# A change to a kernel

A Trainium2 kernel in Tile. Each change is traced through the code before it is run; then its result is given, and at the end why.

## The inputs

From the reference program:

~~~python
D_MODEL = 1024
BATCH = 1
SEQ = 256
DEPTH = 2
N_EVEN = (DEPTH + 1) // 2
N_ODD = DEPTH // 2
HEAD_DIM = 64
CONV_W = 3
A_W = D_MODEL // 2
B_W = D_MODEL - A_W
POOL_WINDOWS = (2, 4, 8, 16)
N_POOL = len(POOL_WINDOWS)
POOL_G = B_W // N_POOL
EV_IN_W = 3 * A_W + B_W
MIX_W = A_W + B_W
H_FOX = D_MODEL // (2 * HEAD_DIM)
H_MOBA = D_MODEL // (2 * HEAD_DIM)
H_ATT = H_FOX + H_MOBA
ATT_W = H_ATT * HEAD_DIM
OD_IN_W = 3 * ATT_W + H_FOX
ATTN_SCALE = HEAD_DIM ** -0.5
FOX_Q_BLOCK = 128
MOBA_BLOCK = 256
MOBA_TOPK = 3
MOBA_Q_CHUNK = 32
T5_BUCKETS = 32
T5_MAX_DIST = 128
FORGET_BIAS_INIT = 2.0
D_FF = 2816
RMS_EPS = 1e-6
kernel_name = "hybrid_conv_pool_fox_moba_trunk"
_drawn_inputs = setup_inputs
def setup_inputs(seed: int = 0) -> dict:
    key = jax.random.key(seed)
    ks = jax.random.split(key, 17)
    f32 = jnp.float32
    def nrm(k, shape, scale):
        return jax.random.normal(k, shape, f32) * scale
    out_scale = (2 * DEPTH) ** -0.5
    return {
        "x": nrm(ks[0], (BATCH, SEQ, D_MODEL), 1.0),
        "mix_norm_g": 1.0 + nrm(ks[1], (DEPTH, D_MODEL), 0.05),
        "ffn_norm_g": 1.0 + nrm(ks[2], (DEPTH, D_MODEL), 0.05),
        "final_norm_g": 1.0 + nrm(ks[3], (D_MODEL,), 0.05),
        "ev_w_in": nrm(ks[4], (N_EVEN, D_MODEL, EV_IN_W), D_MODEL ** -0.5),
        "ev_conv_w": nrm(ks[5], (N_EVEN, CONV_W, A_W), CONV_W ** -0.5),
        "ev_pool_w": nrm(ks[6], (N_EVEN, N_POOL, POOL_G, POOL_G), POOL_G ** -0.5),
        "ev_pool_scale": 1.0 + nrm(ks[7], (N_EVEN, B_W), 0.1),
        "ev_w_out": nrm(ks[8], (N_EVEN, MIX_W, D_MODEL), MIX_W ** -0.5 * out_scale),
        "od_w_in": nrm(ks[9], (N_ODD, D_MODEL, OD_IN_W), D_MODEL ** -0.5),
        "od_b_f": FORGET_BIAS_INIT + nrm(ks[10], (N_ODD, H_FOX), 0.5),
        "od_w_out": nrm(ks[11], (N_ODD, ATT_W, D_MODEL), ATT_W ** -0.5 * out_scale),
        "rel_bias": nrm(ks[12], (T5_BUCKETS, H_MOBA), 0.5),
        "ffn_w_in": nrm(ks[13], (DEPTH, D_MODEL, 2 * D_FF), D_MODEL ** -0.5),
        "ffn_conv_w": nrm(ks[14], (DEPTH, CONV_W, D_FF), CONV_W ** -0.5),
        "ffn_conv_b": nrm(ks[15], (DEPTH, D_FF), 0.02),
        "ffn_w_out": nrm(ks[16], (DEPTH, D_FF, D_MODEL), D_FF ** -0.5 * out_scale),
    }
def setup_inputs(seed=0):
    import zlib
    import numpy as np
    out = dict(_drawn_inputs(seed))
    spreads = {}
    factors = {'od_b_f': 20.175, 'ffn_conv_b': 7.556}
    for name, (base, spread) in spreads.items():
        noise = np.random.default_rng([zlib.crc32(name.encode()), seed]).standard_normal(out[name].shape)
        drawn = base * np.exp(spread * noise) if base else spread * noise
        out[name] = jnp.asarray(drawn.astype(out[name].dtype))
    for name, factor in factors.items():
        out[name] = (out[name] * factor).astype(out[name].dtype)
    return out
~~~

## The kernel

This version passes the check below.

~~~python
import math
from contextlib import ExitStack
import numpy as np
import concourse.bass as bass
import concourse.tile as tile
from concourse import mybir
from concourse.masks import make_identity
from concourse._compat import with_exitstack
F32 = mybir.dt.float32
F32R = mybir.dt.float32r
AF = mybir.ActivationFunctionType
ALU = mybir.AluOpType
PSUM = bass.MemoryType.PSUM
DRAM = bass.MemoryType.DRAM
P = 128
T = 256
D = 1024
NK = D // P
DFF = 2816
NF = DFF // P
NG = 4
GROUPS = (0, 2, 3, 1)
WINDOWS = (2, 4, 8, 16)
PAD = 16
NH = 8
NPAIR = 8
HD = 64
EPS = 1e-6
BIG = 1e30
LAG = 4
PRIO = 200
ORDERED = {mybir.EngineType.PE}
WARM = 4
BLK = 1024
STAGED = 8
SPLIT = 7
LOOK = 6
TAIL = 3
LEAD = 8
FIRST = LEAD + T + 512
V_MIX, V_FFN, V_FIN, V_EC, V_PS, V_FC, V_FB = 0, 16, 32, 40, 52, 56, 188
V_N = 232
@with_exitstack
def trunk(ctx, tc, a, out):
    nc = tc.nc
    pool = lambda name, bufs, **k: ctx.enter_context(tc.tile_pool(name=name, bufs=bufs, **k))
    ctx.enter_context(tc.manual_schedule(engines=ORDERED))
    const = pool("const", 1)
    stg = pool("stg", STAGED)
    wgt = pool("wgt", SPLIT)
    hgp = pool("hgp", 1)
    nrm = pool("nrm", 2)
    drp = pool("drp", 1, space=DRAM)
    psA = pool("psA", 4, space=PSUM)
    psB = pool("psB", 4, space=PSUM)
    order = [4, 5, 6, 7, 0, 1, 2, 3]
    ffn_steps = []
    for f in range(NF):
        ffn_steps.append(("in", f))
        if f >= LAG:
            ffn_steps.append(("out", f - LAG))
    last_steps = ffn_steps + [("out", f) for f in range(NF - LAG, NF - TAIL)]
    ffn_steps += [("out", f) for f in range(NF - LAG, NF - 2)]
    blocks = []
    def block(key, src):
        blocks.append((key, src))
    def even_in_blocks(j, kinds="xy"):
        for kind in kinds:
            for q in range(2):
                block(("e" + kind, j, q), a["ev_in"][GROUPS[j], "xy".index(kind), :, q * BLK:(q + 1) * BLK])
    def even_out_block(j):
        block(("eo", j), a["ev_out"][GROUPS[j % NG] + j // NG * NG])
    even_in_blocks(1)
    even_in_blocks(2)
    even_out_block(0)
    even_in_blocks(3, "x")
    even_out_block(NG)
    even_in_blocks(3, "y")
    for j in range(1, NG):
        even_out_block(j)
        even_out_block(j + NG)
    def ffn_blocks(l):
        steps, n = ((ffn_steps, 2), (last_steps, TAIL))[l]
        for kind, f in steps:
            if kind == "in":
                block(("fu", l, f), a["ff_in"][l, f, :, :BLK])
                block(("fg", l, f), a["ff_in"][l, f, :, BLK:])
            else:
                block(("fo", l, f), a["ff_out"][l, f])
        for f in range(NF - n, NF):
            block(("fo", l, f), a["ff_out"][l, f])
    ffn_blocks(0)
    def value_blocks(n):
        for q in range(4):
            block(("v", n, q), a["od_v"][n, :, q * BLK:(q + 1) * BLK])
    def query_key_blocks(p):
        block(("q", p), a["od_qk"][p, :, :BLK])
        block(("k", p), a["od_qk"][p, :, BLK:])
    value_blocks(0)
    query_key_blocks(order[0])
    value_blocks(1)
    for p in order[1:]:
        query_key_blocks(p)
    for p in order:
        block(("oo", p), a["od_out"][p])
    ffn_blocks(1)
    done = {}
    state = {"next": 0, "used": -1}
    def block_tiles(i):
        return (stg.tile([P, BLK], F32, tag="st", name=f"st{i}"),
                wgt.tile([P, BLK], F32R, tag="hi", name=f"hi{i}"),
                wgt.tile([P, BLK], F32R, tag="lo", name=f"lo{i}"))
    def cut(st, hi, lo, s, e):
        nc.scalar.copy(hi[:, s:e], st[:, s:e])
        nc.vector.tensor_sub(lo[:, s:e], st[:, s:e], hi.bitcast(F32)[:, s:e])
    def emit_block(i):
        key, src = blocks[i]
        st, hi, lo = block_tiles(i)
        piece = 512 if i < 2 else BLK
        for s in range(0, BLK, piece):
            nc.sync.dma_start(st[:, s:s + piece], src[:, s:s + piece])
            cut(st, hi, lo, s, s + piece)
        done[key] = (hi, lo)
    def small_block(pool_, src, name):
        cols = src.shape[-1]
        st = pool_.tile([P, cols], F32, name=name + "s")
        hi = pool_.tile([P, cols], F32R, name=name + "h")
        lo = pool_.tile([P, cols], F32R, name=name + "l")
        nc.sync.dma_start(st, src)
        cut(st, hi, lo, 0, cols)
        return hi, lo
    def ahead(n=LOOK):
        while state["next"] < min(state["used"] + 1 + n, len(blocks)):
            emit_block(state["next"])
            state["next"] += 1
    def weights(key):
        state["used"] = max(state["used"], place[key])
        ahead(0)
        return done.pop(key)
    place = {b[0]: i for i, b in enumerate(blocks)}
    dummy = const.tile([P, T], F32, name="dummy")
    nc.vector.memset(dummy, 0.0)
    pw_ = psA.tile([P, 512], F32, tag="ps", name="pwarm")
    for _ in range(WARM):
        nc.tensor.matmul(pw_[:, :T], dummy[:, :P], dummy, start=True, stop=True)
    vec = const.tile([P, V_N], F32, name="vec")
    ident = const.tile([P, P], F32, name="ident")
    make_identity(nc, ident)
    ones = const.tile([P, 1], F32, name="ones")
    nc.vector.memset(ones, 1.0)
    mhalf = const.tile([P, 2], F32, name="mhalf")
    nc.vector.memset(mhalf, -0.5)
    h = const.tile([P, NK, T], F32, name="h")
    def col(i):
        return vec[:, i:i + 1]
    def new_hg():
        t = hgp.tile([P, NK, 2, T], F32R, tag="hg", name="hg")
        return t[:, :, 0, :], t[:, :, 1, :], t
    def scaled_h(hg, b, g0):
        for k in (2 * b, 2 * b + 1):
            scaled_chunk(hg, k, g0)
    def scaled_chunk(hg, k, g0):
        g = col(g0 + k)
        nc.scalar.activation(hg[0][:, k, :], h[:, k, :], AF.Copy, scale=g)
        nc.vector.scalar_tensor_tensor(hg[1][:, k, :], h[:, k, :], g, hg[0].bitcast(F32)[:, k, :],
                                       op0=ALU.mult, op1=ALU.subtract)
    hg = new_hg()
    warm = const.tile([P, 1], F32, name="warm")
    nc.scalar.activation(warm, ones, AF.Square)
    class Stats:
        def __init__(self):
            self.sum = None
        def feed(self, b, h=h):
            sq = nrm.tile([P, 2, T], F32, tag="sq", name="sq")
            nc.scalar.activation(sq, h[:, 2 * b:2 * b + 2, :], AF.Square)
            if self.sum is None:
                self.sum = sq
            else:
                s = nrm.tile([P, 2, T], F32, tag="sqs", name="sqs")
                nc.gpsimd.tensor_add(s, self.sum, sq)
                self.sum = s
        def columns(self, ps):
            tot = nrm.tile([P, T], F32, tag="tot", name="tot", bufs=1)
            nc.gpsimd.tensor_add(tot, self.sum[:, 0, :], self.sum[:, 1, :])
            self.p = ps.tile([P, 512], F32, tag="ps", name="pst")
            for i in range(2):
                nc.tensor.matmul(self.p[:, i:i + 1], tot[:, i * P:(i + 1) * P], ones, start=True, stop=True)
            self.rcol = rstd(self.p)
            return self.rcol
        def rows(self):
            for i in range(2):
                nc.tensor.transpose(self.p[:, 256 + i * P:256 + (i + 1) * P],
                                    self.rcol[:, i:i + 1].to_broadcast([P, P]), ident)
            rrow = nrm.tile([P, T], F32, tag="rrow", name="rrow")
            nc.scalar.copy(rrow, self.p[:, 256:512])
            return rrow
    def rstd(p):
        var = nrm.tile([P, 2], F32, tag="var", name="var")
        nc.vector.tensor_scalar(var, p[:, 0:2], 1.0 / D, EPS, op0=ALU.mult, op1=ALU.add)
        rcol = nrm.tile([P, 2], F32, tag="rcol", name="rcol")
        nc.gpsimd.tensor_tensor(rcol, var, mhalf, op=ALU.pow)
        return rcol
    fs = ExitStack()
    fst = fs.enter_context(tc.tile_pool(name="fst", bufs=1))
    first = fst.tile([P, NK, FIRST], F32, name="first")
    w0h, w0l = ([wgt.tile([P, 2, 512], F32R, tag=t, name=f"{t}{m}_0") for m in range(4)] for t in ("hi", "lo"))
    x0 = first[:, :, LEAD:LEAD + T]
    w0 = first[:, :, LEAD + T:]
    resid = {"t": x0}
    rc = const.tile([P, PAD], F32, name="rc")
    for k in range(NK):
        for s, e in ((0, LEAD + T), (LEAD + T, FIRST)) if k == 0 else ((0, FIRST),):
            nc.sync.dma_start(first[:, k, s:e], a["first"][k, :, s:e])
    st = Stats()
    with tc.manual_schedule(engines={mybir.EngineType.Activation, mybir.EngineType.DVE}):
        for k in range(NK):
            g = first[:, k, 0:1]
            nc.scalar.activation(hg[0][:, k, :], x0[:, k, :], AF.Copy, scale=g)
            wh, wl = (t[k // 2][:, k % 2, :] for t in (w0h, w0l))
            if k == 0:
                nc.vector.tensor_copy(wh, w0[:, k, :])
            else:
                nc.scalar.copy(wh, w0[:, k, :])
            nc.vector.scalar_tensor_tensor(hg[1][:, k, :], x0[:, k, :], g, hg[0].bitcast(F32)[:, k, :],
                                           op0=ALU.mult, op1=ALU.subtract)
            nc.vector.tensor_sub(wl, w0[:, k, :], w0h[k // 2].bitcast(F32)[:, k % 2, :])
        for b in range(4):
            st.feed(b, x0)
    ahead(6)
    nc.sync.dma_start(vec, a["vec"])
    nc.sync.dma_start(rc, a["rcnt"])
    def mm3(o, wh, wl, xh, xl, start, stop, skip=False):
        nc.tensor.matmul(o, wh, xh, start=start, stop=False, skip_group_check=skip)
        nc.tensor.matmul(o, wh, xl, start=False, stop=False, skip_group_check=skip)
        nc.tensor.matmul(o, wl, xh, start=False, stop=stop, skip_group_check=skip)
    def in_chunk(o, w, hg, between=None):
        for k in range(NK):
            if k == NK // 2 and between is not None:
                between()
            s = k * P
            mm3(o, w[0][:, s:s + P], w[1][:, s:s + P], hg[0][:, k, :], hg[1][:, k, :], k == 0, k == NK - 1)
    def in_pair(z, at, hg, between=None):
        for k in range(NK):
            if k == NK // 2 and between is not None:
                between()
            for c in range(2):
                wh, wl = at(k, c)
                mm3(z[:, c, :], wh, wl, hg[0][:, k, :], hg[1][:, k, :], k == 0 and c == 0, k == NK - 1, skip=True)
    def in_halves(z, w, k, x, first=False, last=False):
        wh, wl = (t[:, k * P:(k + 1) * P] for t in w)
        nc.tensor.matmul(z, wh, x[:, k], start=first, stop=False, skip_group_check=True)
        nc.tensor.matmul(z[:, 1, :], wl, x[:, k, 0, :], start=False, stop=last, skip_group_check=True)
    def split(pool_, src, scale, name, bufs=None, between=None):
        kw = {} if bufs is None else {"bufs": bufs}
        hi = pool_.tile([P, T], F32R, tag=name + "h", name=name + "h", **kw)
        lo = pool_.tile([P, T], F32R, tag=name + "l", name=name + "l", **kw)
        if scale is None:
            nc.scalar.copy(hi, src)
        else:
            nc.scalar.activation(hi, src, AF.Copy, scale=scale)
        if between is not None:
            between()
        if scale is None:
            nc.vector.tensor_sub(lo, src, hi.bitcast(F32))
        else:
            nc.vector.scalar_tensor_tensor(lo, src, scale, hi.bitcast(F32), op0=ALU.mult, op1=ALU.subtract)
        return hi, lo
    class Acc:
        def __init__(self, ps):
            self.t = [ps.tile([P, 2, T], F32, tag="ps", name=f"acc{b}") for b in range(4)]
            self.first = [True] * NK
        def add(self, dc, w, y, last):
            o = self.t[dc // 2][:, dc % 2, :]
            s = dc * P
            mm3(o, w[0][:, s:s + P], w[1][:, s:s + P], y[0], y[1],
                self.first[dc] and dc % 2 == 0, last, skip=True)
            self.first[dc] = False
        def add_all(self, w, y):
            for dc in range(NK):
                self.add(dc, w, y, False)
    class TokenAcc:
        def __init__(self, ps):
            self.t = [[ps.tile([P, 512], F32, tag="ps", name=f"ta{i}{n}") for n in range(2)] for i in range(2)]
            for k in range(NK):
                for i in range(2):
                    nc.tensor.matmul(self.t[i][k // 4][:, (k % 4) * P:(k % 4 + 1) * P], h[:, k, i * P:(i + 1) * P],
                                     ident, is_transpose=True, start=k % 4 == 0, stop=False, skip_group_check=True)
        def add(self, i, n, w, y, last):
            s = slice(n * 512, (n + 1) * 512)
            yh, yl = (x[:, i * P:(i + 1) * P] for x in y)
            mm3(self.t[i][n], yh, yl, w[0][:, s], w[1][:, s], False, last, skip=True)
        def add_all(self, w, y):
            for i in range(2):
                for n in range(2):
                    self.add(i, n, w, y, False)
    def close(acc, tail, b, between=None):
        for dc in (2 * b, 2 * b + 1):
            if dc % 2 and between is not None:
                between()
            for i, (w, y) in enumerate(tail):
                acc.add(dc, w, y, i == len(tail) - 1)
        c = slice(2 * b, 2 * b + 2)
        nc.vector.tensor_add(h[:, c, :], acc.t[b], resid["t"][:, c, :])
    def boundary(acc, tail, g0):
        st = Stats()
        hg = new_hg()
        with tc.high_priority(offset=PRIO):
            for b in range(4):
                close(acc, tail, b)
                scaled_h(hg, b, g0)
        for b in range(4):
            st.feed(b)
        ahead()
        return st, hg
    def conv_a(t, u, w0, bias=None):
        if bias is None:
            nc.scalar.activation(t, u, AF.Copy, scale=col(w0 + 2))
        else:
            nc.scalar.activation(t, u, AF.Identity, scale=col(w0 + 2), bias=bias)
    def conv_b(t, u, w0):
        nc.vector.scalar_tensor_tensor(t[:, 1:], u[:, :T - 1], col(w0 + 1), t[:, 1:], op0=ALU.mult, op1=ALU.add)
        nc.vector.scalar_tensor_tensor(t[:, 2:], u[:, :T - 2], col(w0), t[:, 2:], op0=ALU.mult, op1=ALU.add)
    with tc.tile_pool(name="ev", bufs=2) as ev, tc.tile_pool(name="evc", bufs=1) as evc:
        n_lv = sum(i + 2 for i in range(NG))
        lv = evc.tile([P, n_lv, PAD + T], F32, name="lv")
        nc.gpsimd.memset(lv[:, :, 0:PAD], 0.0)
        ya, yb, pooled = {}, {}, {}
        def pool_sums(j, z):
            j = GROUPS[j]
            at = sum(i + 2 for i in range(j))
            nc.vector.tensor_mul(lv[:, at, PAD:], z, rrow)
            for i in range(j + 1):
                s = 1 << i
                nc.gpsimd.tensor_add(lv[:, at + i + 1, PAD:], lv[:, at + i, PAD:], lv[:, at + i, PAD - s:PAD + T - s])
        def pool_less(j):
            j = GROUPS[j]
            at = sum(i + 2 for i in range(j))
            us, cur = lv[:, at, PAD:], at + j + 1
            w = WINDOWS[j]
            pp = ev.tile([P, T], F32, tag="pp", name="pp")
            nc.vector.scalar_tensor_tensor(pp[:, w - 1:], lv[:, cur, PAD + w - 1:], 1.0 / w, us[:, w - 1:],
                                           op0=ALU.mult, op1=ALU.subtract)
            nc.vector.tensor_mul(pp[:, :w - 1], lv[:, cur, PAD:PAD + w - 1], rc[:, :w - 1])
            nc.vector.tensor_sub(pp[:, :w - 1], pp[:, :w - 1], us[:, :w - 1])
            pooled[GROUPS.index(j)] = split(ev, pp, None, "pp_", bufs=3)
        def pool_map(j):
            zp = psA.tile([P, 2, T], F32, tag="ps", name="zp")
            ph = pooled.pop(j)
            g = GROUPS[j]
            mm3(zp[:, 0, :], pwb[0][:, g * P:(g + 1) * P], pwb[1][:, g * P:(g + 1) * P], ph[0], ph[1], True, True)
            yb[j] = split(ev, zp[:, 0, :], col(V_PS + g), "yb", bufs=4)
        def conv_half(j, zx, zy):
            cv = ev.tile([P, T], F32, tag="cv", name="cv")
            nc.vector.tensor_mul(cv, zx[:, 1, :], rrow2)
            nc.vector.tensor_mul(cv, zy[:, 0, :], cv)
            t = ev.tile([P, T], F32, tag="t", name="t")
            conv_a(t, cv, V_EC + 3 * GROUPS[j])
            gb = ev.tile([P, T], F32, tag="gb", name="gb")
            nc.vector.tensor_mul(gb, zy[:, 1, :], rrow)
            conv_b(t, cv, V_EC + 3 * GROUPS[j])
            y = ev.tile([P, T], F32, tag="y", name="y")
            nc.vector.tensor_mul(y, t, gb)
            ya[j] = split(ev, y, None, "ya", bufs=4)
        def even_add(j):
            acc.add_all(weights(("eo", j)), ya[j] if j < NG else yb[j - NG])
            ahead()
        rows_box = []
        def even_in(kind, j, between=None):
            z = (psB if j == 1 else psA).tile([P, 2, T], F32, tag="ps", name="z" + kind)
            w = [weights(("e" + kind, j, q)) for q in range(2)]
            def at(k, c):
                b = (k % 4) * 256 + c * P
                return w[k // 4][0][:, b:b + P], w[k // 4][1][:, b:b + P]
            in_pair(z, at, hg, between)
            return z
        zx0, zy0 = (psA.tile([P, 2, T], F32, tag="ps", name="z" + kind) for kind in "xy")
        for k in range(NK):
            products = [(w, x, c) for c in range(4) for w, x in ((w0h, 0), (w0h, 1), (w0l, 0))]
            if k == 0:
                products = [(w, x, c) for w, x in ((w0h, 0), (w0h, 1), (w0l, 0)) for c in range(4)]
            for n, (w, x, c) in enumerate(products):
                nc.tensor.matmul((zx0, zy0)[c // 2][:, c % 2, :], w[k // 2][:, k % 2, c * P:(c + 1) * P], hg[x][:, k, :],
                                 start=k == 0 and w is w0h and x == 0 and c % 2 == 0,
                                 stop=k == NK - 1 and w is w0l, skip_group_check=True)
        pwb = small_block(evc, a["ev_pw"], "pw")
        zx = even_in("x", 1)
        st.columns(psB)
        zy = even_in("y", 1, lambda: rows_box.append(st.rows()))
        rrow = rows_box[0]
        rrow2 = evc.tile([P, T], F32, name="rrow2")
        nc.vector.tensor_mul(rrow2, rrow, rrow)
        pool_sums(0, zx0[:, 0, :])
        conv_half(0, zx0, zy0)
        pool_less(0)
        pool_sums(1, zx[:, 0, :])
        ahead()
        conv_half(1, zx, zy)
        pool_less(1)
        ahead()
        zx = even_in("x", 2)
        pool_sums(2, zx[:, 0, :])
        ahead()
        zy = even_in("y", 2)
        conv_half(2, zx, zy)
        pool_less(2)
        pool_map(0)
        acc = Acc(psB)
        ahead()
        even_add(0)
        pool_map(1)
        zx = even_in("x", 3)
        pool_sums(3, zx[:, 0, :])
        ahead()
        even_add(NG)
        pool_map(2)
        zy = even_in("y", 3)
        conv_half(3, zx, zy)
        pool_less(3)
        ahead()
        even_add(1)
        even_add(NG + 1)
        pool_map(3)
        even_add(2)
        even_add(NG + 2)
        tail = [(weights(("eo", NG - 1)), ya[NG - 1]), (weights(("eo", 2 * NG - 1)), yb[NG - 1])]
        st, hg = boundary(acc, tail, V_FFN)
    resid["t"] = h
    fs.close()
    def ffn(l, st, hg, ps_z, ps_acc, kind_acc, end, aside=None):
        with tc.tile_pool(name=f"ff{l}", bufs=2) as fp:
            acc = None
            ready = {}
            rrow = None
            early = []
            def new_z():
                return [ps_z.tile([P, 2, T], F32, tag="ps", name=f"z{c}") for c in "ug"]
            def added(z):
                zs = fp.tile([P, 2, T], F32, tag="zs", name="zs", bufs=3)
                zb = fp.tile([P, 2, T], F32, tag="zb", name="zb")
                for c in range(2):
                    nc.scalar.copy(zb[:, c, :], z[c][:, 1, :])
                    nc.vector.tensor_add(zs[:, c, :], z[c][:, 0, :], zb[:, c, :])
                return zs
            def gate(f, zs):
                nc.vector.tensor_mul(zs, zs, rrow[:, None, :].to_broadcast([P, 2, T]))
                t = fp.tile([P, T], F32, tag="t", name="t")
                conv_a(t, zs[:, 0, :], V_FC + (l * NF + f) * 3, bias=col(V_FB + l * NF + f))
                conv_b(t, zs[:, 0, :], V_FC + (l * NF + f) * 3)
                s = fp.tile([P, T], F32, tag="s", name="s")
                nc.scalar.activation(s, t, AF.Silu)
                y = fp.tile([P, T], F32, tag="y", name="y")
                nc.vector.tensor_mul(y, s, zs[:, 1, :])
                ready[f] = split(fp, y, None, "y_", bufs=LAG + 2)
            steps, n = ((ffn_steps, 2), (last_steps, TAIL))[l]
            for kind, f in steps:
                if kind == "out":
                    if acc is None:
                        acc = kind_acc(ps_acc)
                    acc.add_all(weights(("fo", l, f)), ready.pop(f))
                    ahead()
                    continue
                wu, wg = weights(("fu", l, f)), weights(("fg", l, f))
                z = new_z()
                if f == 0:
                    for k in range(NK):
                        for c in range(2):
                            in_halves(z[c], (wu, wg)[c], k, hg[2], k == 0, k == NK - 1)
                    early = added(z)
                    ahead()
                    continue
                for c in range(2):
                    for k in range(NK):
                        in_halves(z[c], (wu, wg)[c], k, hg[2], k == 0, k == NK - 1)
                    if f == 1 and c == 0:
                        st.columns(ps_acc)
                    if f == 2 and c == 0:
                        rrow = st.rows()
                        for b in range(2):
                            gate(b, (early, zs)[b])
                zs = added(z)
                if f >= 2:
                    gate(f, zs)
                ahead()
                if aside is not None and f == 2:
                    aside(ps_acc)
            tail = [(weights(("fo", l, k)), ready.pop(k)) for k in range(NF - n, NF)]
            return end(acc, tail)
    rowd = drp.tile([NH, 384], F32, name="rowd")
    def t5_rows(ps):
        relb = const.tile([32, NH], F32, name="relb")
        nc.gpsimd.dma_start(relb, a["rel_bias"])
        hot = nrm.tile([P, T], F32, tag="tot", name="hot", bufs=1)
        nc.gpsimd.dma_start(hot[:32, :], a["hot"])
        prow = ps.tile([P, 512], F32, tag="ps", name="prow")
        nc.tensor.matmul(prow[:NH, :T], relb, hot[:32, :], start=True, stop=True)
        row = nrm.tile([P, 2, T], F32, tag="sq", name="row")
        row = row.rearrange("p a b -> p (a b)")[:NH, :384]
        nc.gpsimd.memset(row[:, :P - 1], BIG)
        nc.vector.tensor_copy(row[:, P - 1:383], prow[:NH, :T])
        nc.gpsimd.memset(row[:, 383:], BIG)
        nc.gpsimd.dma_start(rowd, row)
    st, hg = ffn(0, st, hg, psA, psB, Acc, lambda acc, tail: boundary(acc, tail, V_MIX + NK), t5_rows)
    with tc.tile_pool(name="od", bufs=2) as od, tc.tile_pool(name="odc", bufs=1) as odc:
        bf = odc.tile([NH, 1], F32, name="bf")
        nc.gpsimd.dma_start(bf, a["od_b_f"])
        va = [odc.tile([P, D], F32, name=f"va{i}") for i in range(2)]
        def values(n):
            pv = [psA.tile([P, 512], F32, tag="ps", name=f"pv{i}") for i in range(2)]
            for q in range(4):
                w = weights(("v", n, q))
                for kk in range(2):
                    k = q * 2 + kk
                    for i in range(2):
                        xh, xl = (x[:, k, i * P:(i + 1) * P] for x in hg[:2])
                        wh, wl = (x[:, kk * 512:(kk + 1) * 512] for x in w)
                        nc.tensor.matmul(pv[i], xh, wh, start=k == 0, stop=False)
                        nc.tensor.matmul(pv[i], xh, wl, start=False, stop=False)
                        nc.tensor.matmul(pv[i], xl, wh, start=False, stop=k == NK - 1)
                    if n == 0 and k == 6:
                        st.columns(psA)
                ahead()
            for i in range(2):
                nc.scalar.activation(va[i][:, n * 512:(n + 1) * 512], pv[i], AF.Copy, scale=st.rcol[:, i:i + 1])
        values(0)
        wf = small_block(odc, a["od_f"], "wf")
        pf = psA.tile([P, 512], F32, tag="ps", name="pf")
        for k in range(NK):
            mm3(pf[:NH, :T], wf[0][:, k * NH:(k + 1) * NH], wf[1][:, k * NH:(k + 1) * NH],
                hg[0][:, k, :], hg[1][:, k, :], k == 0, k == NK - 1)
        rrow = st.rows()
        rq = odc.tile([P, T], F32, name="rq")
        nc.vector.tensor_scalar(rq, rrow, -(HD ** -0.5), None, op0=ALU.mult)
        xg = odc.tile([NH, T], F32, name="xg")
        nc.vector.tensor_mul(xg, pf[:NH, :T], rrow[:NH, :])
        nc.vector.tensor_scalar(xg, xg, bf, None, op0=ALU.add)
        ab = odc.tile([NH, T], F32, name="ab")
        nc.vector.scalar_tensor_tensor(ab, xg, -1.0, xg, op0=ALU.mult, op1=ALU.max)
        nc.scalar.activation(ab, ab, AF.Exp, scale=-1.0)
        nc.scalar.activation(ab, ab, AF.Ln, bias=1.0)
        fc = odc.tile([NH, 2, P + T], F32, name="fc")
        nc.gpsimd.memset(fc[:, :, :P], 0.0)
        nc.vector.scalar_tensor_tensor(fc[:, 0, P:], xg, 0.0, ab, op0=ALU.min, op1=ALU.subtract)
        cur = 0
        for i in range(8):
            s = 1 << i
            nc.gpsimd.tensor_add(fc[:, 1 - cur, P:], fc[:, cur, P:], fc[:, cur, P - s:P + T - s])
            cur = 1 - cur
        fd = drp.tile([NH, T], F32, name="fd")
        nc.gpsimd.dma_start(fd, fc[:, cur, P:])
        fq = odc.tile([P, 2 * NH], F32, name="fq")
        def f_columns():
            pq = psA.tile([P, 512], F32, tag="ps", name="pq")
            for i in range(2):
                nc.tensor.transpose(pq[:, i * NH:(i + 1) * NH], fc[:, cur, P + i * P:P + (i + 1) * P],
                                    ident[:NH, :NH])
            nc.vector.tensor_copy(fq, pq[:, :2 * NH])
        def pair_bias(p):
            b = od.tile([P, 2, T], F32, tag="bias", name="bias", bufs=3)
            if p < 4:
                s = fd[:, :]
                src = bass.AP(tensor=s.tensor, offset=s.offset + 2 * p * T, ap=[[0, P], [T, 2], [1, T]])
            else:
                s = rowd[:, :]
                src = bass.AP(tensor=s.tensor, offset=s.offset + (2 * p - NH) * 384, ap=[[1, P], [384, 2], [1, T]])
            nc.gpsimd.dma_start(b, src)
            return b
        def fox_bias(hh, fbh):
            nb = od.tile([P, 384], F32, tag="nb", name="nb")
            nc.gpsimd.tensor_scalar(nb[:, :T], fbh, fq[:, NH + hh:NH + hh + 1], None, op0=ALU.subtract)
            nc.gpsimd.tensor_scalar(nb[:, T:], fbh[:, :P], fq[:, hh:hh + 1], None, op0=ALU.subtract)
            nc.gpsimd.affine_select(nb[:, P:].rearrange("p (a b) -> p a b", a=2),
                                    nb[:, P:].rearrange("p (a b) -> p a b", a=2),
                                    pattern=[[0, 2], [-1, P]], compare_op=ALU.is_ge, fill=BIG, base=0,
                                    channel_multiplier=1)
            return nb[:, :T], nb[:, T:]
        def bias_of(p):
            b = pair_bias(p)
            if p < 4:
                return [fox_bias(2 * p + s, b[:, s, :]) for s in range(2)]
            return [(b[:, s, ::-1], b[:, s, P - 1::-1]) for s in range(2)]
        def scores(qs, ks, bias):
            pr2 = []
            sums = []
            ps = [psB.tile([P, 512], F32, tag="ps", name=f"ps_s{s}") for s in range(2)]
            for q, e in ((slice(P, T), slice(0, T)), (slice(0, P), slice(T, T + P))):
                for n, (x, y) in enumerate(((0, 0), (0, 1), (1, 0))):
                    for s in range(2):
                        r = slice(s * HD, (s + 1) * HD)
                        nc.tensor.matmul(ps[s][:, e], qs[x][r, q], ks[y][r, :e.stop - e.start], start=n == 0, stop=n == 2)
            for s in range(2):
                n1, n0 = bias[s]
                lg = od.tile([P, 384], F32, tag="lg", name="lg")
                mx = od.tile([P, 2], F32, tag="mx", name="mx")
                nc.vector.tensor_tensor_reduce(lg[:, :T], ps[s][:, :T], n1, 1.0, 3e38, op0=ALU.add, op1=ALU.min,
                                               accum_out=mx[:, 0:1])
                nc.vector.tensor_tensor_reduce(lg[:, T:], ps[s][:, T:T + P], n0, 1.0, 3e38, op0=ALU.add, op1=ALU.min,
                                               accum_out=mx[:, 1:2])
                sm = od.tile([P, 2], F32, tag="sm", name="sm")
                pr = od.tile([P, 384], F32, tag="pr", name="pr", bufs=4)
                nc.scalar.activation(pr[:, :T], lg[:, :T], AF.Exp, scale=-1.0, bias=mx[:, 0:1], accum_out=sm[:, 0:1])
                nc.scalar.activation(pr[:, T:], lg[:, T:], AF.Exp, scale=-1.0, bias=mx[:, 1:2], accum_out=sm[:, 1:2])
                sums.append(sm)
                pr2.append(pr)
            for sm, pr in zip(sums, pr2):
                rs = od.tile([P, 2], F32, tag="rs", name="rs")
                nc.vector.reciprocal(rs, sm)
                nc.vector.tensor_scalar(pr[:, :T], pr[:, :T], rs[:, 0:1], None, op0=ALU.mult)
                nc.vector.tensor_scalar(pr[:, T:], pr[:, T:], rs[:, 1:2], None, op0=ALU.mult)
            return pr2
        def turn(pr2):
            out2 = []
            for pr in pr2:
                pt = psB.tile([P, 512], F32, tag="ps", name="ps_t")
                nc.tensor.transpose(pt[:, 0:P], pr[:, T:], ident)
                nc.tensor.transpose(pt[:, P:2 * P], pr[:, 0:P], ident)
                nc.tensor.transpose(pt[:, 2 * P:3 * P], pr[:, P:2 * P], ident)
                ptb = od.tile([P, 384], F32, tag="ptb", name="ptb")
                nc.scalar.copy(ptb, pt[:, :384])
                out2.append(ptb)
            return out2
        def mix(p, ptbs):
            po = psB.tile([P, 512], F32, tag="ps", name="po")
            for s, ptb in enumerate(ptbs):
                hh = 2 * p + s
                o = po[s * HD:(s + 1) * HD]
                nc.tensor.matmul(o[:, :T], va[0][:, hh * HD:(hh + 1) * HD], ptb[:, :T], start=True, stop=False)
                nc.tensor.matmul(o[:, P:T], va[1][:, hh * HD:(hh + 1) * HD], ptb[:, T:], start=False, stop=True)
            ready[p] = split(od, po[:, :T], None, "yo", bufs=8)
        ready = {}
        def queries(p, between=None):
            z = psA.tile([P, 512], F32, tag="ps", name="zq")
            in_chunk(z[:, :T], weights(("q", p)), hg, between)
            qf = od.tile([P, T], F32, tag="qf", name="qf")
            nc.vector.tensor_mul(qf, z[:, :T], rq)
            ahead()
            return split(od, qf, None, "qs")
        def keys(p, between=None):
            z = psA.tile([P, 512], F32, tag="ps", name="zk")
            in_chunk(z[:, :T], weights(("k", p)), hg, between)
            kf = od.tile([P, T], F32, tag="kf", name="kf")
            nc.vector.tensor_mul(kf, z[:, :T], rrow)
            ahead()
            return split(od, kf, None, "ks")
        qs, ks, pr, pb, turned = {}, {}, {}, {}, {}
        def score(i):
            pr[i] = scores(qs.pop(i), ks.pop(i), pb.pop(i))
        def turn_at(i):
            if i >= 0:
                turned[i] = turn(pr.pop(i))
        def mix_at(i):
            if i >= 0:
                mix(order[i], turned.pop(i))
        for i, p in enumerate(order):
            pb[i] = bias_of(p)
            qs[i] = queries(p, lambda: turn_at(i - 2))
            if i >= 1:
                score(i - 1)
            ks[i] = keys(p, lambda: mix_at(i - 2))
            if i == 0:
                values(1)
            if i == 2:
                f_columns()
        acc = Acc(psA)
        def odd_add(i):
            acc.add_all(weights(("oo", order[i])), ready[order[i]])
        odd_add(0)
        turn_at(NPAIR - 2)
        score(NPAIR - 1)
        odd_add(1)
        mix_at(NPAIR - 2)
        odd_add(2)
        turn_at(NPAIR - 1)
        odd_add(3)
        mix_at(NPAIR - 1)
        odd_add(4)
        odd_add(5)
        tail = [(weights(("oo", p)), ready[p]) for p in order[-2:]]
        st, hg = boundary(acc, tail, V_FFN + NK)
    def final(acc, tail):
        with tc.tile_pool(name="fin", bufs=1) as fin:
            gb = fin.tile([P, D], F32, name="gb")
            gsrc = a["gfin"]
            nc.gpsimd.dma_start(gb, bass.AP(tensor=gsrc.tensor, offset=gsrc.offset, ap=[[0, P], [1, D]]))
            sums = fin.tile([P, 2, 2], F32, name="sums")
            junk = fin.tile([P, 512], F32, name="junk")
            hg_ = fin.tile([P, 2, 512], F32, name="hg_")
            o = fin.tile([P, 2, D], F32, name="o")
            var = fin.tile([P, 2], F32, name="var")
            rcol = fin.tile([P, 2], F32, name="rcol")
            def products(i, n):
                for m, (w, y) in enumerate(tail):
                    acc.add(i, n, w, y, m == len(tail) - 1)
                nc.scalar.activation(junk, acc.t[i][n], AF.Square, accum_out=sums[:, i, n:n + 1])
                if n == 0:
                    nc.vector.tensor_mul(hg_[:, i, :], acc.t[i][0], gb[:, :512])
                    nc.vector.tensor_scalar(var[:, i:i + 1], sums[:, i, 0:1], 1.0 / D, EPS, op0=ALU.mult, op1=ALU.add)
            def send(i, queue):
                r, v = rcol[:, i:i + 1], var[:, i:i + 1]
                nc.vector.scalar_tensor_tensor(v, sums[:, i, 1:2], 1.0 / D, v, op0=ALU.mult, op1=ALU.add)
                nc.gpsimd.tensor_tensor(r, v, mhalf[:, 0:1], op=ALU.pow)
                nc.vector.scalar_tensor_tensor(o[:, i, 512:], acc.t[i][1], r, gb[:, 512:], op0=ALU.mult, op1=ALU.mult)
                nc.scalar.activation(o[:, i, :512], hg_[:, i, :], AF.Copy, scale=r)
                queue.dma_start(out[i, :, :512], o[:, i, :512])
                nc.sync.dma_start(out[i, :, 512:], o[:, i, 512:])
            products(0, 0)
            products(0, 1)
            products(1, 0)
            send(0, nc.sync)
            products(1, 1)
            send(1, nc.scalar)
    def ordered_final(acc, tail):
        with tc.manual_schedule(engines={mybir.EngineType.Activation, mybir.EngineType.DVE}):
            final(acc, tail)
    ffn(1, st, hg, psB, psA, TokenAcc, ordered_final)
def _t5_bucket():
    dist = np.arange(T)
    exact = 16
    d = np.maximum(dist, 1).astype(np.float32)
    lg = exact + (np.log(d / np.float32(exact)) / np.float32(math.log(128 / exact)) * np.float32(16)).astype(np.int32)
    return np.where(dist < exact, dist, np.minimum(lg, 31))
def _layout(i):
    def chunks(w):
        k, f = w.shape
        return w.reshape(k // P, P, f // P, P).transpose(2, 1, 0, 3).reshape(f // P, P, k)
    def cols(v):
        return v.reshape(-1, P).T
    a = {}
    fcw = i["ffn_conv_w"].reshape(2, 3, NF, P).transpose(3, 0, 2, 1).reshape(P, -1)
    ecw = i["ev_conv_w"][0].reshape(3, NG, P).transpose(2, 1, 0).reshape(P, -1)
    a["vec"] = np.concatenate([cols(i["mix_norm_g"]), cols(i["ffn_norm_g"]), cols(i["final_norm_g"]), ecw,
                               cols(i["ev_pool_scale"][0]), fcw, cols(i["ffn_conv_b"])], axis=1)
    e = chunks(i["ev_w_in"][0])
    e = np.stack([e[12:16], e[4:8], e[8:12], e[0:4]]).reshape(4, NG, P, NK, P)
    f = np.zeros((NK, P, FIRST), np.float32)
    f[:, :, 0] = i["mix_norm_g"][0].reshape(NK, P)
    f[:, :, LEAD:LEAD + T] = i["x"][0].T.reshape(NK, P, T)
    f[:, :, LEAD + T:] = e[:, GROUPS[0]].transpose(2, 1, 0, 3).reshape(NK, P, 4 * P)
    a["first"] = f
    a["ev_in"] = e.reshape(2, 2, NG, P, NK, P).transpose(2, 0, 3, 4, 1, 5).reshape(NG, 2, P, 2 * D)
    a["ev_pw"] = i["ev_pool_w"][0].transpose(1, 0, 2).reshape(P, NG * P)
    a["ev_out"] = i["ev_w_out"][0].reshape(NK, P, D)
    ff = []
    for l in range(2):
        c = chunks(i["ffn_w_in"][l])
        ff.append(np.concatenate([c[:NF], c[NF:]], axis=2))
    a["gfin"] = i["final_norm_g"].reshape(1, D)
    a["ff_in"] = np.stack(ff)
    a["ff_out"] = i["ffn_w_out"].reshape(2, NF, P, D)
    w = i["od_w_in"][0]
    c = chunks(w[:, :2 * D])
    a["od_qk"] = np.concatenate([c[:NK], c[NK:]], axis=2)
    a["od_v"] = w[:, 2 * D:3 * D].reshape(NK, P, 2, 512).transpose(2, 1, 0, 3).reshape(2, P, NK * 512)
    a["od_f"] = w[:, 3 * D:].reshape(NK, P, NH).transpose(1, 0, 2).reshape(P, NK * NH)
    a["od_out"] = i["od_w_out"][0].reshape(NK, P, D)
    a["od_b_f"] = i["od_b_f"].reshape(NH, 1)
    a["rel_bias"] = i["rel_bias"]
    hot = np.zeros((32, T), np.float32)
    hot[_t5_bucket(), np.arange(T)] = -1.0
    a["hot"] = hot
    a["rcnt"] = np.broadcast_to((1.0 / np.arange(1, PAD + 1)).astype(np.float32), (P, PAD))
    return a
def kernel(**inputs):
    import concourse.bacc as _bacc
    from concourse.bass_utils import run_bass_kernel_spmd as _run
    inputs = {k: np.asarray(v) for k, v in inputs.items()}
    nc = _bacc.Bacc("TRN2", target_bir_lowering=False, num_devices=1)
    arrays, aps = {}, {}
    for name, v in _layout(inputs).items():
        v = np.ascontiguousarray(v)
        arrays[f"in_{name}"] = v
        aps[name] = nc.dram_tensor(f"in_{name}", v.shape, mybir.dt.from_np(v.dtype), kind="ExternalInput").ap()
    out = nc.dram_tensor("out", (2, P, D), F32, kind="ExternalOutput").ap()
    with tile.TileContext(nc) as tc:
        trunk(tc, aps, out)
    r = _run(nc, [arrays], core_ids=[0])
    return np.asarray(r.results[0]["out"]).reshape(1, T, D)
~~~

## The check

Each version is built for the chip and then run in the instruction-level simulator with its race detector on. The run must end, and the outputs must be finite and agree with the reference within bounds. A version can fail by a data race, a semaphore race, a deadlock, NaN or inf, wrong values, a read of memory that it has not written, or a refusal by the build. The simulator fills memory that was never written with NaN and refuses most reads of bytes that still belong to an earlier tile. Tile gives a tile its slot at its first write; tiles of one tag take their slots in the order in which the code first writes them, while other ready work may be reordered; a deadlock over slots is found when the kernel is built. The race detector takes semaphore waits and drains, with what follows from them, as order. Queue order serves between TensorE's matmuls and transposes, except in the row-tile case below; on another engine it does not order a compute instruction's write after an earlier compute instruction's read, whatever the distance. It also counts as data races, when nothing orders them, two engines on one PSUM bank and 32-partition quadrant, reads included; two matmuls from different row tiles of one tiling mode into one bank and quadrant; and two Pool instructions in which different Q7 cores both read or both write the same 16 partitions, the cores being counted from each operand's start partition. A wait on an engine's compute instruction covers its earlier compute instructions. Most reads of SBUF or PSUM bytes last written under another tensor's name are refused, padding included.

## Change 1, to the kernel above

~~~diff
--- before.py
+++ after.py
@@ -250,6 +250,21 @@
         wh, wl = (t[:, k * P:(k + 1) * P] for t in w)
         nc.tensor.matmul(z, wh, x[:, k], start=first, stop=False, skip_group_check=True)
         nc.tensor.matmul(z[:, 1, :], wl, x[:, k, 0, :], start=False, stop=last, skip_group_check=True)
+    ROWS = (slice(0, P // 2), slice(P // 2, P))
+    def in_rows(zs, ws, x, first, last):
+        for k in range(NK):
+            for lo in (0, 1):
+                for z, w, r in zip(zs, ws, ROWS):
+                    wk = w[lo][r, k * P:(k + 1) * P]
+                    if lo:
+                        nc.tensor.matmul(z[:, 1, :], wk, x[r, k, 0, :], start=False, stop=last and k == NK - 1,
+                                         skip_group_check=True)
+                    else:
+                        nc.tensor.matmul(z, wk, x[r, k], start=first and k == 0, stop=False, skip_group_check=True)
+    def mm3_rows(os, ss, ms, start):
+        for n, (i, j) in enumerate(((0, 0), (0, 1), (1, 0))):
+            for o, st_, mv, r, go in zip(os, ss, ms, ROWS, start):
+                nc.tensor.matmul(o, st_[i][r], mv[j][r], start=go and n == 0, stop=False, skip_group_check=True)
     def split(pool_, src, scale, name, bufs=None, between=None):
         kw = {} if bufs is None else {"bufs": bufs}
         hi = pool_.tile([P, T], F32R, tag=name + "h", name=name + "h", **kw)
@@ -278,6 +293,15 @@
         def add_all(self, w, y):
             for dc in range(NK):
                 self.add(dc, w, y, False)
+        UNITS = 8
+        def add_rows(self, w, y, units):
+            for u in units:
+                dcs = [u // 4 + 2 * ((u + v) % 4) for v in (0, 2)]
+                mm3_rows([self.t[dc // 2][:, dc % 2, :] for dc in dcs],
+                         [[x[:, dc * P:(dc + 1) * P] for x in w] for dc in dcs], (y, y),
+                         [self.first[dc] and dc % 2 == 0 for dc in dcs])
+                for dc in dcs:
+                    self.first[dc] = False
     class TokenAcc:
         def __init__(self, ps):
             self.t = [[ps.tile([P, 512], F32, tag="ps", name=f"ta{i}{n}") for n in range(2)] for i in range(2)]
@@ -289,10 +313,12 @@
             s = slice(n * 512, (n + 1) * 512)
             yh, yl = (x[:, i * P:(i + 1) * P] for x in y)
             mm3(self.t[i][n], yh, yl, w[0][:, s], w[1][:, s], False, last, skip=True)
-        def add_all(self, w, y):
-            for i in range(2):
-                for n in range(2):
-                    self.add(i, n, w, y, False)
+        UNITS = 4
+        def add_rows(self, w, y, units):
+            at = [divmod((u + v) % 4, 2) for u in units for v in (0, 2)]
+            for pair in zip(at[::2], at[1::2]):
+                mm3_rows([self.t[i][n] for i, n in pair], [[x[:, i * P:(i + 1) * P] for x in y] for i, n in pair],
+                         [[x[:, n * 512:(n + 1) * 512] for x in w] for i, n in pair], (False, False))
     def close(acc, tail, b, between=None):
         for dc in (2 * b, 2 * b + 1):
             if dc % 2 and between is not None:
@@ -452,15 +478,30 @@
                 nc.vector.tensor_mul(y, s, zs[:, 1, :])
                 ready[f] = split(fp, y, None, "y_", bufs=LAG + 2)
             steps, n = ((ffn_steps, 2), (last_steps, TAIL))[l]
+            def out_step(f, between=None):
+                nonlocal acc
+                if acc is None:
+                    acc = kind_acc(ps_acc)
+                w, y, n = weights(("fo", l, f)), ready.pop(f), acc.UNITS
+                acc.add_rows(w, y, range(n // 2))
+                if between is not None:
+                    between()
+                acc.add_rows(w, y, range(n // 2, n))
+                ahead()
             for kind, f in steps:
                 if kind == "out":
-                    if acc is None:
-                        acc = kind_acc(ps_acc)
-                    acc.add_all(weights(("fo", l, f)), ready.pop(f))
-                    ahead()
+                    if f >= NF - LAG:
+                        out_step(f)
                     continue
                 wu, wg = weights(("fu", l, f)), weights(("fg", l, f))
                 z = new_z()
+                if f >= LAG:
+                    in_rows(z, (wu, wg), hg[2], True, False)
+                    def rest():
+                        in_rows(z[::-1], (wg, wu), hg[2], False, True)
+                        gate(f, added(z))
+                    out_step(f - LAG, rest)
+                    continue
                 if f == 0:
                     for k in range(NK):
                         for c in range(2):
~~~

### Trace

1. The hunks in order.
- Hunk 1 adds `ROWS` (partitions 0:64 and 64:128), `in_rows` and `mm3_rows`. These are matmuls with 64 contraction rows that alternate between two PSUM tiles. They read `wgt` tags `hi`/`lo`, `hg` and `y_h`/`y_l`.
- Hunk 2 adds `Acc.add_rows`: 8 units, two `dc` per unit, into `acc0..acc3` (`psB` in layer 0).
- Hunk 3 replaces `TokenAcc.add_all` with `add_rows`: 4 units into `ta00..ta11` (`psA` in layer 1).
- Hunk 4 adds `out_step`. For `f >= 4` the order becomes `in_rows`, half of the out units, `rest()`, then the other half. Out steps below 18 are skipped in the loop.

2. Are all steps and names still served? The interleaved `("out", f - LAG)` entries are 0..17, all skipped by `if f >= NF - LAG`, and `out_step(f - LAG, rest)` runs them for f = 4..21. Layer 0 then runs outs 18 and 19 with tail 20 and 21. Layer 1 runs out 18 with tail 19..21. `n` inside `out_step` is local, so `range(NF - n, NF)` keeps 2 or 3. `TokenAcc.add_all` had only the replaced caller. Each `("fo", l, f)` is popped once.

3. Are the operands legal? In `in_rows`, `wk` is [64, 128] float32r, `x[r, k]` is [64, 2, 256], and `z` is [128, 2, 256] fp32, which is 512 columns and one bank. Stationary and moving operands are cut by the same `r`, so both start at partition 0 or both at 64. The Trainium skill ("TensorE: Matmul & The Clock Gate") asks that the row tile position match the operands' start partition, at 0/32/64/96, which holds. In `mm3_rows`, `st_[i][r]` and `mv[j][r]` share `r` as well. The widest output is 512 columns in `TokenAcc`. No printed operand gives ground for a refusal.

4. Can slots deadlock?
- `wgt`, 7 slots: the block order is fu f, fg f, fo f−4. `ahead()` runs at the end of `out_step` with `used` at fo f−4 and emits up to `used + 6`. That needs blocks up to `used − 1` (fg f) released, and their last readers in `rest()` are already traced.
- `y_`, 6 slots: `gate(f, ...)` writes y f while y f−4 still has units to go, so five are live.
- `ps_z`, 4 slots: two per `f`, freed by `added(z)`, which depends only on earlier matmuls.
- `ps_acc`, 4 slots: `pst` and `prow` have their last readers at f = 2, before the accumulators are first written at f = 4.
No cycle forms.

5. Values in `in_rows`. The first call gives `z[0]` = wu rows 0:64 and `z[1]` = wg rows 64:128, each with `start` at k = 0, lo = 0, covering the whole bank. The swapped call adds wg rows 0:64 to `z[1]` and wu rows 64:128 to `z[0]` with `start=False`. The hi·hi product lands in half 0, and hi·lo and lo·hi land in half 1, as in `in_halves`. In program order the sums are complete.

6. `Acc.add_rows` by hand, with `dcs = [u // 4 + 2 * ((u + v) % 4) for v in (0, 2)]`; the first entry is rows 0:64 and the second is rows 64:128.
- u=0: dc 0 (acc0), dc 4 (acc2), both with start.
- u=1: dc 2 (acc1), dc 6 (acc3), both with start.
- u=2: dc 4 (acc2), dc 0 (acc0), no start.
- u=3: dc 6 (acc3), dc 2 (acc1).
- u=4..7: dc (1,5), (3,7), (5,1), (7,3).
Each dc receives both row halves. An odd dc meets bits cleared by its bank's start, so its first write overwrites and the later ones add. Later trips have `first` all False, and the tail uses `add` with full rows. The arithmetic is right if the writes are ordered.

7. Are they ordered? At layer 0, f = 4, unit 0 writes `acc2[:, 0, :]` from rows 64:128 (three matmuls, all 128 output partitions). Unit 2 writes the same bytes from rows 0:64, with only the six matmuls of unit 1 in between. Both are 64-row tiles, so they are different row tiles of one tiling mode in one bank and all four quadrants. `acc0` has the mirrored pair. All of units 0..3 lie in the single call `acc.add_rows(w, y, range(n // 2))`, before `between()`.
The Trainium skill ("PSUM — Partial Sum Buffer") states that different row tiles may not access one bank at the same time and that software must synchronise them. The check refuses queue order across row tiles, and Tile gives two TensorE instructions queue order alone.

8. Could an incidental wait supply the order? It would have to be a TensorE wait on a producer that itself follows unit 0.
- Unit 2 reads `w` and `y`, written by `cut` and `split` before unit 0, which already waited on them.
- Unit 1 first writes `acc1` and `acc3` and may wait for their `psB` slots. Those are released by readers from before f = 4: the `rrow` copy, the `row` copy, or the even-layer `close` adds. None follows unit 0.
- No ScalarE or VectorE instruction reads an accumulator before `close`.
- No drain or barrier is printed.
The pair is unordered on every schedule, which is a data race in PSUM.

9. Anything earlier? Steps f = 0..3 are unchanged. The first `in_rows` call keeps rows 0:64 on `z[0]` and rows 64:128 on `z[1]` for all k, in two live tiles and therefore two banks. Its slots are taken after the ScalarE and VectorE reads in `added` of an earlier `z`, which Tile covers with waits. Units 0 and 1 touch four different banks. The first conflict is the first matmul of unit 2.

10. The remaining places.
- `rest()` writes `z[1]` from rows 0:64 after the first call wrote it from rows 64:128. Only units 0..3 lie between, and they carry no wait that follows the first call, so this is a second race of the same kind.
- `TokenAcc.add_rows`: units 0 and 1 send rows 0:64 to `ta00`, `ta01` and rows 64:128 to `ta10`, `ta11`; units 2 and 3 swap them. With `between` set, only TensorE work of `rest()` sits between on that queue. For out 18 nothing does, as `between` is None. The same conflict returns there.
- The removed block held only `add_all` and `ahead()`, both replaced in `out_step`. It takes no explicit wait with it.
- Space: no new SBUF or PSUM tile is allocated.

11. Weighing. Shapes, slots and accumulation flags close in steps 2 to 6, so the build should succeed and the values would agree in program order. The certain fault, and the first met, is the unit 0 / unit 2 pair on `acc2` and `acc0` at layer 0, f = 4: two row tiles writing one bank with no semaphore between them. The `z` swap and the `TokenAcc` swap follow later. The forecast is a data race reported by the detector.

Verdict before the run: it fails with a data race (chance of passing: 8 in 100).

### Result

The version failed with a data race.

~~~text
PsumBankConflict: PSUM bank conflict (core 0): PE WRITE(acc2_1453) and the earlier PE WRITE(acc2_1453) both use PSUM bank 6, partitions 0-31, and nothing orders them: the earlier instruction is PE instruction #767 and engine PE is only synchronized with PE instructions through #697. PSUM collision: two Tensor Engine matmuls from different row tiles (stationary operands at SBUF partitions 64 and 0, tiling mode 64x128) write the same PSUM bank quadrant (partitions 0-127 and 0-127) without ordering. The PE array runs different row tiles of one tiling mode concurrently; on trn2 this is NRT error 1004 (PSUM_COLLISION) at 4 or more fp32 columns per matmul and silently wrong sums at 1-2 columns.
Prior Instruction I-1460 :  PE Matmult out=[dt.float32@acc2_1453_set:[[512, 128], [1, 256]]] in=[dt.float32r@y_h_1277_set+16384:[[256, 64], [1, 256]], dt.float32r@lo30_1331_set+66048:[[1024, 64], [1, 128]]] start_tensor_calc=False stop_tensor_calc=False tile_size=(64, 128) tile_position=(64, 0) 
Current Instruction I-1467 :  PE Matmult out=[dt.float32@acc2_1453_set:[[512, 128], [1, 256]]] in=[dt.float32r@y_h_1277_set:[[256, 64], [1, 256]], dt.float32r@hi30_1330_set+512:[[1024, 64], [1, 128]]] start_tensor_calc=False stop_tensor_calc=False tile_size=(64, 128) tile_position=(0, 0) 
~~~

## Trying a fix

Steps 7 and 10 found it: #767 (I-1460) is unit 0's last matmul, rows 64:128 into `acc2`; I-1467 is unit 2's first, rows 0:64. PE is synchronized only through #697. A repair must supply semaphore order or an explicit drain at every row-tile swap: `Acc`, `TokenAcc`, `z`, and between successive steps.

~~~diff
--- before.py
+++ after.py
@@ -295,7 +295,9 @@
                 self.add(dc, w, y, False)
         UNITS = 8
-        def add_rows(self, w, y, units):
+        def cells(self):
+            return [t[:, :, 0] for t in self.t]
+        def add_rows(self, w, y, units, f):
             for u in units:
-                dcs = [u // 4 + 2 * ((u + v) % 4) for v in (0, 2)]
+                dcs = [(0, 2, 1, 3)[u % 4] + 4 * ((u // 4 + f + v) % 2) for v in (0, 1)]
                 mm3_rows([self.t[dc // 2][:, dc % 2, :] for dc in dcs],
                          [[x[:, dc * P:(dc + 1) * P] for x in w] for dc in dcs], (y, y),
@@ -315,6 +317,8 @@
             mm3(self.t[i][n], yh, yl, w[0][:, s], w[1][:, s], False, last, skip=True)
         UNITS = 4
-        def add_rows(self, w, y, units):
-            at = [divmod((u + v) % 4, 2) for u in units for v in (0, 2)]
+        def cells(self):
+            return [t[:, 0:2] for row in self.t for t in row]
+        def add_rows(self, w, y, units, f):
+            at = [divmod((u + v + 2 * f) % 4, 2) for u in units for v in (0, 2)]
             for pair in zip(at[::2], at[1::2]):
                 mm3_rows([self.t[i][n] for i, n in pair], [[x[:, i * P:(i + 1) * P] for x in y] for i, n in pair],
@@ -479,4 +483,8 @@
                 ready[f] = split(fp, y, None, "y_", bufs=LAG + 2)
             steps, n = ((ffn_steps, 2), (last_steps, TAIL))[l]
+            def settle(cells):
+                for c in cells:
+                    seen = fp.tile([P, 2], F32, tag="seen", name="seen")
+                    nc.vector.tensor_copy(seen, c)
             def out_step(f, between=None):
                 nonlocal acc
@@ -484,8 +492,9 @@
                     acc = kind_acc(ps_acc)
                 w, y, n = weights(("fo", l, f)), ready.pop(f), acc.UNITS
-                acc.add_rows(w, y, range(n // 2))
+                acc.add_rows(w, y, range(n // 2), f)
+                settle(acc.cells())
                 if between is not None:
                     between()
-                acc.add_rows(w, y, range(n // 2, n))
+                acc.add_rows(w, y, range(n // 2, n), f)
                 ahead()
             for kind, f in steps:
@@ -498,4 +507,5 @@
                 if f >= LAG:
                     in_rows(z, (wu, wg), hg[2], True, False)
+                    settle([t[:, :, 0] for t in z])
                     def rest():
                         in_rows(z[::-1], (wg, wu), hg[2], False, True)
~~~

Each half keeps one row tile per bank, and the parity of `f` carries that assignment into the next step. At each swap VectorE reads every bank, so TensorE's next write must wait for a read that followed the old row tile. All cells read are already written. `seen` adds little SBUF. The main risk is a refusal of reads inside an open accumulation group; a mode change to the full-row tail is a smaller one. Chance of passing: 80 in 100.

The patched version passed the check.

The patched version passed, unrun on a chip. The passing run confirms that these reads in the middle of the sums are allowed here, where all matmuls into the banks read have `skip_group_check=True`; the hunks were not tested singly. It cures the fault: each swap waits for a VectorE read. "A repair must supply semaphore order" also "between successive steps" is too strong: the parity of `f` removes that swap. TensorE gives up free running at swaps; outs 18 and 19 have no `between` work there.

## Why change 1 failed

The rule stands in the check, in the message and in the Trainium skill ("PSUM — Partial Sum Buffer"), which agree: different row tiles of one tiling mode writing one bank and quadrant need synchronisation by software. Before the change these matmuls used all 128 rows, so TensorE queue order was enough.

At the 256 columns of these matmuls, an overlap on a chip raises error 1004. The six matmuls of unit 1 stand between the two reported writes; neither version was run on a chip to see whether they would overlap.

The trace in hindsight. Steps 6 to 8 decided it. Step 9 named the first conflicting matmul correctly.

Step 10 has one false line: "held only `add_all` and `ahead()`". The removed block also held `acc = kind_acc(ps_acc)`, which `out_step` repeats, so the finding stands.

The first result settles steps 3 and 4, since the build passed, and step 8, since order reached only #697. The gap to #767 is 70 = 6 + 32 + 32, so #697 is likely the `prow` matmul of `t5_rows`, the last TensorE instruction before the matmuls of f = 3. The patched version bears out the values of step 5, as it keeps `in_rows`; for step 6 it changes which `dc` each unit takes. The races of step 10 were never reported by a run of their own, and the patched version orders those places together with the first.

To carry over. When a change makes several row tiles of one tiling mode write PSUM, list for each bank and 32-partition quadrant which row tile writes it in issue order. Each change of row tile there needs order from a semaphore wait or a drain between the earlier matmul and the later one, because TensorE queue order does not count there. Regrouping the writes so that the row tile stays the same removes the need.
